# Depth-0 expert loop: row and hidden-state transposes moved from the tensor engine to 32×32 vector-engine transposes

A Trainium2 kernel in raw Bass, reviewed for correctness before it was run.

## The reference

~~~python
import math
import jax, jax.numpy as jnp
from jax import lax
import numpy as np
D_MODEL = 1024
BATCH = 1
SEQ = 512
DEPTH = 2
CTX_LEN = 256
GRID_W = 64
HEAD_DIM = 64
N_HEADS_A = (D_MODEL // 2) // HEAD_DIM
N_KV_A = N_HEADS_A // 4
GQA_GROUP = N_HEADS_A // N_KV_A
WINDOW = 128
BLOCK = 128
BAND = BLOCK + 2 * WINDOW
CONV_CH = D_MODEL // 4
CONV_W = 3
DIFF_DIM = 32
N_HEADS_C = (D_MODEL // 4) // (2 * DIFF_DIM)
N_EXPERTS = 16
EXPERT_FF = D_MODEL
CAPACITY_FACTOR = 2
ROPE_THETA = 10000.0
EPS = 1e-6
NEG_INF = -1e30
A_Q = N_HEADS_A * HEAD_DIM
A_KV = N_KV_A * HEAD_DIM
C_QK = N_HEADS_C * 2 * DIFF_DIM
C_V = N_HEADS_C * 2 * DIFF_DIM
PROJ_SPLITS = (A_Q, A_KV, A_KV, CONV_CH, CONV_CH, CONV_CH, C_QK, C_QK, C_V)
PROJ_DIM = A_Q + 2 * A_KV + 3 * CONV_CH + 2 * C_QK + C_V
MIX_DIM = A_Q + CONV_CH + C_V
kernel_name = 'hybrid_parallel_heads_ec_moe_dit'
def _rmsnorm(x, g):
    xf = x.astype(jnp.float32)
    y = xf * lax.rsqrt(jnp.mean(xf * xf, axis=-1, keepdims=True) + EPS)
    return (y * g.astype(jnp.float32)).astype(x.dtype)
def _split_proj(p):
    outs, start = [], 0
    for w in PROJ_SPLITS:
        outs.append(p[..., start:start + w])
        start += w
    return outs
def _axial_angles(L, n):
    rows = L // GRID_W
    row = jnp.broadcast_to(jnp.arange(rows, dtype=jnp.float32)[:, None], (rows, GRID_W)).reshape(-1)
    col = jnp.broadcast_to(jnp.arange(GRID_W, dtype=jnp.float32)[None, :], (rows, GRID_W)).reshape(-1)
    inv = ROPE_THETA ** (-jnp.arange(0, n, 2, dtype=jnp.float32) / n)
    return row[:, None] * inv[None, :], col[:, None] * inv[None, :]
def _rotate(x, ang):
    shape = (1, ang.shape[0]) + (1,) * (x.ndim - 3) + (ang.shape[1],)
    cos = jnp.cos(ang).reshape(shape).astype(x.dtype)
    sin = jnp.sin(ang).reshape(shape).astype(x.dtype)
    x1, x2 = jnp.split(x, 2, axis=-1)
    return jnp.concatenate([x1 * cos - x2 * sin, x2 * cos + x1 * sin], axis=-1)
def _rope_2d(x):
    L, d = x.shape[1], x.shape[-1]
    ang_r, ang_c = _axial_angles(L, d // 2)
    xr, xc = jnp.split(x, 2, axis=-1)
    return jnp.concatenate([_rotate(xr, ang_r), _rotate(xc, ang_c)], axis=-1)
def _window_gqa(q, k, v, kc, vc, sink):
    B, L, H, dh = q.shape
    Lc = kc.shape[1]
    nblk = L // BLOCK
    qb = jnp.moveaxis((q * dh ** -0.5).reshape(B, nblk, BLOCK, N_KV_A, GQA_GROUP, dh), 1, 0)
    pad = ((0, 0), (WINDOW, WINDOW), (0, 0), (0, 0))
    kp = jnp.pad(k, pad)
    vp = jnp.pad(v, pad)
    sink_l = jnp.broadcast_to(sink.astype(jnp.float32).reshape(1, N_KV_A, GQA_GROUP, 1, 1),
                              (B, N_KV_A, GQA_GROUP, BLOCK, 1))
    def block(args):
        qi, i = args
        start = i * BLOCK
        kb = lax.dynamic_slice_in_dim(kp, start, BAND, axis=1)
        vb = lax.dynamic_slice_in_dim(vp, start, BAND, axis=1)
        qpos = start + jnp.arange(BLOCK)
        kpos = start - WINDOW + jnp.arange(BAND)
        ok = (jnp.abs(qpos[:, None] - kpos[None, :]) <= WINDOW) & (kpos >= 0)[None, :] & (kpos < L)[None, :]
        s_loc = jnp.einsum('bqkgd,bskd->bkgqs', qi, kb).astype(jnp.float32)
        s_loc = jnp.where(ok, s_loc, NEG_INF)
        s_ctx = jnp.einsum('bqkgd,bckd->bkgqc', qi, kc).astype(jnp.float32)
        p = jax.nn.softmax(jnp.concatenate([s_ctx, s_loc, sink_l], axis=-1), axis=-1).astype(v.dtype)
        return (jnp.einsum('bkgqc,bckd->bqkgd', p[..., :Lc], vc)
                + jnp.einsum('bkgqs,bskd->bqkgd', p[..., Lc:Lc + BAND], vb))
    out = lax.map(block, (qb, jnp.arange(nblk)))
    return jnp.moveaxis(out, 0, 1).reshape(B, L, H * dh)
def _ctx_gqa(qc, kc, vc, sink):
    B, Lc, H, dh = qc.shape
    qg = (qc * dh ** -0.5).reshape(B, Lc, N_KV_A, GQA_GROUP, dh)
    s = jnp.einsum('bqkgd,bckd->bkgqc', qg, kc).astype(jnp.float32)
    sink_l = jnp.broadcast_to(sink.astype(jnp.float32).reshape(1, N_KV_A, GQA_GROUP, 1, 1),
                              (B, N_KV_A, GQA_GROUP, Lc, 1))
    p = jax.nn.softmax(jnp.concatenate([s, sink_l], axis=-1), axis=-1)[..., :Lc].astype(vc.dtype)
    return jnp.einsum('bkgqc,bckd->bqkgd', p, vc).reshape(B, Lc, H * dh)
def _short_conv(h, gb, gc, w):
    L = h.shape[1]
    half = CONV_W // 2
    up = jnp.pad(gc * h, ((0, 0), (half, half), (0, 0)))
    y = sum(up[:, j:j + L] * w[j] for j in range(CONV_W))
    return gb * y
def _diff_weights(qi, K, lam):
    d = qi.shape[-1]
    s = jnp.einsum('bqhjd,bkhjd->bhjqk', qi * d ** -0.5, K).astype(jnp.float32)
    p = jax.nn.softmax(s, axis=-1)
    return p[:, :, 0] - lam * p[:, :, 1]
def _diff_attn_latent(q, k, v, kc, vc, lam):
    B, L, H, _, d = q.shape
    K = jnp.concatenate([kc, k], axis=1)
    V = jnp.concatenate([vc, v], axis=1)
    qb = jnp.moveaxis(q.reshape(B, L // BLOCK, BLOCK, H, 2, d), 1, 0)
    def block(qi):
        a = _diff_weights(qi, K, lam).astype(V.dtype)
        return jnp.einsum('bhqk,bkhe->bqhe', a, V)
    out = lax.map(block, qb)
    return jnp.moveaxis(out, 0, 1).reshape(B, L, H, 2 * d)
def _diff_attn_ctx(qc, kc, vc, lam):
    a = _diff_weights(qc, kc, lam).astype(vc.dtype)
    return jnp.einsum('bhqk,bkhe->bqhe', a, vc)
def _mixer(hx, hc, w_in, w_out, sink, conv_w, lam_p, subln, lam_init, need_ctx):
    B, L, _ = hx.shape
    Lc = hc.shape[1]
    qa, ka, va, cin, cb, cc, qd, kd, vd = _split_proj(hx @ w_in)
    qa_c, ka_c, va_c, cin_c, cb_c, cc_c, qd_c, kd_c, vd_c = _split_proj(hc @ w_in)
    ka_c = ka_c.reshape(B, Lc, N_KV_A, HEAD_DIM)
    va_c = va_c.reshape(B, Lc, N_KV_A, HEAD_DIM)
    ya = _window_gqa(_rope_2d(qa.reshape(B, L, N_HEADS_A, HEAD_DIM)),
                     _rope_2d(ka.reshape(B, L, N_KV_A, HEAD_DIM)),
                     va.reshape(B, L, N_KV_A, HEAD_DIM), ka_c, va_c, sink)
    yb = _short_conv(cin, cb, cc, conv_w)
    lp = lam_p.astype(jnp.float32)
    lam = jnp.exp(jnp.sum(lp[0] * lp[1])) - jnp.exp(jnp.sum(lp[2] * lp[3])) + lam_init
    kd_c = kd_c.reshape(B, Lc, N_HEADS_C, 2, DIFF_DIM)
    vd_c = vd_c.reshape(B, Lc, N_HEADS_C, 2 * DIFF_DIM)
    yd = _diff_attn_latent(_rope_2d(qd.reshape(B, L, N_HEADS_C, 2, DIFF_DIM)),
                           _rope_2d(kd.reshape(B, L, N_HEADS_C, 2, DIFF_DIM)),
                           vd.reshape(B, L, N_HEADS_C, 2 * DIFF_DIM), kd_c, vd_c, lam)
    yd = (_rmsnorm(yd, subln) * (1.0 - lam_init)).reshape(B, L, C_V)
    out_x = jnp.concatenate([ya, yb, yd], axis=-1) @ w_out
    if not need_ctx:
        return out_x, None
    yac = _ctx_gqa(qa_c.reshape(B, Lc, N_HEADS_A, HEAD_DIM), ka_c, va_c, sink)
    ybc = _short_conv(cin_c, cb_c, cc_c, conv_w)
    ydc = _diff_attn_ctx(qd_c.reshape(B, Lc, N_HEADS_C, 2, DIFF_DIM), kd_c, vd_c, lam)
    ydc = (_rmsnorm(ydc, subln) * (1.0 - lam_init)).reshape(B, Lc, C_V)
    out_c = jnp.concatenate([yac, ybc, ydc], axis=-1) @ w_out
    return out_x, out_c
def _ec_moe(h, router, w_gate, w_up, w_down):
    B, n, _ = h.shape
    cap = CAPACITY_FACTOR * n // N_EXPERTS
    aff = jax.nn.softmax((h @ router).astype(jnp.float32), axis=-1)
    g, idx = lax.top_k(jnp.swapaxes(aff, 1, 2), cap)
    bidx = jnp.arange(B)[:, None, None]
    xs = h[bidx, idx]
    a = jnp.einsum('becd,edf->becf', xs, w_gate)
    u = jnp.einsum('becd,edf->becf', xs, w_up)
    y = jnp.einsum('becf,efd->becd', jax.nn.silu(a) * u, w_down) * g[..., None].astype(h.dtype)
    return jnp.zeros_like(h).at[bidx, idx].add(y)
def setup_inputs(seed: int = 0) -> dict:
    key = jax.random.key(seed)
    ks = jax.random.split(key, 20)
    D = D_MODEL
    f32 = jnp.float32
    def nrm(k, shape, s):
        return jax.random.normal(k, shape, f32) * s
    return {
        'x': nrm(ks[0], (BATCH, SEQ, D), 1.0),
        'c': nrm(ks[1], (BATCH, D), 1.0),
        'ctx': nrm(ks[2], (BATCH, CTX_LEN, D), 1.0),
        'c_ctx': nrm(ks[3], (D,), 1.0),
        'w_ada': nrm(ks[4], (DEPTH, D, 6 * D), 0.5 * D ** -0.5),
        'b_ada': nrm(ks[5], (DEPTH, 6 * D), 0.02),
        'norm1': 1.0 + nrm(ks[6], (DEPTH, D), 0.02),
        'norm2': 1.0 + nrm(ks[7], (DEPTH, D), 0.02),
        'w_in': nrm(ks[8], (DEPTH, D, PROJ_DIM), D ** -0.5),
        'w_out': nrm(ks[9], (DEPTH, MIX_DIM, D), MIX_DIM ** -0.5),
        'attn_sink': nrm(ks[10], (DEPTH, N_HEADS_A), 0.5),
        'conv_w': nrm(ks[11], (DEPTH, CONV_W, CONV_CH), CONV_W ** -0.5),
        'diff_lambda': nrm(ks[12], (DEPTH, 4, DIFF_DIM), 0.1),
        'diff_subln': 1.0 + nrm(ks[13], (DEPTH, 2 * DIFF_DIM), 0.02),
        'router': nrm(ks[14], (DEPTH, D, N_EXPERTS), D ** -0.5),
        'w_gate': nrm(ks[15], (DEPTH, N_EXPERTS, D, EXPERT_FF), D ** -0.5),
        'w_up': nrm(ks[16], (DEPTH, N_EXPERTS, D, EXPERT_FF), D ** -0.5),
        'w_down': nrm(ks[17], (DEPTH, N_EXPERTS, EXPERT_FF, D), EXPERT_FF ** -0.5),
        'norm_final': 1.0 + nrm(ks[18], (D,), 0.02),
    }
def reference(x, c, ctx, c_ctx, w_ada, b_ada, norm1, norm2, w_in, w_out, attn_sink, conv_w,
              diff_lambda, diff_subln, router, w_gate, w_up, w_down, norm_final):
    silu_c = jax.nn.silu(c)
    silu_cc = jax.nn.silu(c_ctx)
    for l in range(DEPTH):
        need_ctx = l < DEPTH - 1
        mod_x = silu_c @ w_ada[l] + b_ada[l]
        mod_c = silu_cc @ w_ada[l] + b_ada[l]
        sh1, sc1, g1, sh2, sc2, g2 = jnp.split(mod_x[:, None, :], 6, axis=-1)
        csh1, csc1, cg1, csh2, csc2, cg2 = jnp.split(mod_c, 6, axis=-1)
        lam_init = 0.8 - 0.6 * math.exp(-0.3 * l)
        hx = _rmsnorm(x, norm1[l]) * (1.0 + sc1) + sh1
        hc = _rmsnorm(ctx, norm1[l]) * (1.0 + csc1) + csh1
        ox, oc = _mixer(hx, hc, w_in[l], w_out[l], attn_sink[l], conv_w[l], diff_lambda[l],
                        diff_subln[l], lam_init, need_ctx)
        x = x + g1 * ox
        hx2 = _rmsnorm(x, norm2[l]) * (1.0 + sc2) + sh2
        x = x + g2 * _ec_moe(hx2, router[l], w_gate[l], w_up[l], w_down[l])
        if need_ctx:
            ctx = ctx + cg1 * oc
            hc2 = _rmsnorm(ctx, norm2[l]) * (1.0 + csc2) + csh2
            ctx = ctx + cg2 * _ec_moe(hc2, router[l], w_gate[l], w_up[l], w_down[l])
    return _rmsnorm(x, norm_final)
_drawn_inputs = setup_inputs
def setup_inputs(seed=0):
    import zlib
    import numpy as np
    out = dict(_drawn_inputs(seed))
    spreads = {}
    factors = {'norm1': 5.367,
     'norm2': 6.235,
     'attn_sink': 8.0,
     'diff_subln': 190.915,
     'norm_final': 23.819,
     'diff_lambda': 2.739}
    for name, (base, spread) in spreads.items():
        noise = np.random.default_rng([zlib.crc32(name.encode()), seed]).standard_normal(out[name].shape)
        drawn = base * np.exp(spread * noise) if base else spread * noise
        out[name] = __import__('jax').numpy.asarray(drawn.astype(out[name].dtype))
    for name, factor in factors.items():
        out[name] = (out[name] * factor).astype(out[name].dtype)
    return out
~~~

## The kernel before

This version passed the check below.

Parts that the change does not touch are left out, as marked.

~~~python
import math
from contextlib import ExitStack
import numpy as np
import concourse.bass as bass
from concourse import mybir
F32 = mybir.dt.float32
F32R = mybir.dt.float32r
BF16 = mybir.dt.bfloat16
U32 = mybir.dt.uint32
ALU = mybir.AluOpType
ACT = mybir.ActivationFunctionType
AX_X = mybir.AxisListType.X
P = 128
GRID_W = 64
ROPE_THETA = 10000.0
EPS = 1e-6
MASKED = -1e30
RING = 12
SLOT = 2048
HEAD = 64
DIFF = 32
CAPACITY_FACTOR = 2
CONV_W = 3
SMALL = 174
LAMBDAS = 256
def rope_tables(seq):
# ... lines 27 to 39 left out
    return np.ascontiguousarray(tab.reshape(seq // P, P, -1).transpose(1, 0, 2))
def by_partition(w, rows, cols=None):
    k, n = w.shape[-2:]
    cols = cols or n
# ... lines 44 to 47 left out
def small_columns(c, c_ctx, norm1, norm2, conv_w, diff_subln, b_ada, attn_sink, diff_lambda):
    rows = [a.reshape(-1, P) for a in (c, c_ctx, norm1, norm2, conv_w, np.tile(diff_subln, (1, 2)), b_ada)]
    flat = [np.broadcast_to(a.reshape(1, -1), (P, a.size)) for a in (attn_sink, diff_lambda)]
    return np.ascontiguousarray(np.concatenate([a.T for a in rows] + flat, 1))
def build_program(nc, x, ctx, w_ada, w_in, w_out, router, w_gate, w_up, w_down, norm_final, small_in, rope, numbers, out):
    DEPTH, D = w_ada.shape[0], x.shape[2]
    PROJ = 256 * w_in.shape[1]
    SEQ, CTX = x.shape[1], ctx.shape[1]
    NX, NC = SEQ // P, CTX // P
    NB = NX + NC
    T = NB * P
    KD = D // P
    NE = router.shape[3]
    F = w_gate.shape[5]
    KF = F // P
    CAPX, CAPC = CAPACITY_FACTOR * SEQ // NE, CAPACITY_FACTOR * CTX // NE
    CAP = CAPX + CAPC
    HW = D // (2 * HEAD)
    NKV = HW // 4
    PAIRS = HW // 2
    HD = D // (8 * DIFF)
    NG = 2 * HD
    assert (D, F, KD, NX, NC, NE, HW, HD, PROJ) == (1024, 1024, 8, 4, 2, 16, 8, 4, 2304)
    assert (CAPX, CAPC) == (64, 32)
    UNITS_E = 12
    es = ExitStack()
    def sb(name, shape, dt=F32):
        return es.enter_context(nc.sbuf_tensor(name, shape, dt))
    def sem(name):
        return es.enter_context(nc.semaphore(name))
    res = nc.dram_tensor("residual", (T, D), F32, kind="Internal").ap()
    xnd = nc.dram_tensor("normed_rows", (T, D), F32, kind="Internal").ap()
# ... lines 80 to 82 left out
    BIG = 7680
# ... lines 84 to 97 left out
    NPROB = 6
    prob = [area(BIG + 9984 + 769 * n, 769) for n in range(NPROB)]
    PT = [area(BIG + 14598, 6, P), area(BIG + 15366, 6, P)]
    PT += [ring[:, 11, 768 * n:768 * n + 768].rearrange("p (a m) -> p a m", a=6) for n in range(2)]
    dout = ring[:, 10, 0:2 * T].rearrange("p (c m) -> p c m", c=2)
    WK = BIG + 14592
# ... lines 104 to 109 left out
    PADX, PADC = SEQ + 2, CTX + 2
# ... lines 111 to 134 left out
    LATE = [SLOT * n for n in range(6)]
    EXTRA = [LATE, [BIG + 10240, BIG + 12288, BIG + 14336] + LATE[0:4]]
    EARLY = [0, 3]
# ... lines 138 to 143 left out
    LISTS = 80
# ... lines 145 to 185 left out
    psum = es.enter_context(nc.psum_tensor("psum", [P, 4096], F32))
# ... lines 187 to 200 left out
    ADA_REST = [(0, g) for g in range(4, 12)] + [(l, g) for l in range(1, DEPTH) for g in range(12)]
    ADA_D = 2 * (NB + 1)
    ADA_SLOT, ADA_SLOTS = 5, 3
# ... lines 204 to 220 left out
    TURN = [RING + len(x) for x in EXTRA]
# ... lines 222 to 304 left out
    SUMS_AT, GAIN_AT = 2, 5
    def gain_chunk(l, st):
        c = st.i - 4 * nq(l) - GAIN_AT
        return divmod(c, 2) if st.kind == "W" and 0 <= c < 2 * nq(l) else None
    def sums_here(l, st):
        return st.i - 4 * nq(l) == SUMS_AT
    ATT = [attention(l) for l in range(DEPTH)]
# ... lines 312 to 319 left out
    def conv_piece(l, i):
        plan = conv_plan(l)
        return plan[i] if 0 <= i < len(plan) else (None, None, range(0))
    def ends(ks):
        return len(ks) > 0 and ks[-1] == KD - 1
    def conv_results(l, i):
        return sum(ends(ks) for _, _, ks in conv_plan(l)[:max(i, 0)])
    ADA_STEPS = (1, 3, 5, 7, 9, 11)
    def ada_at(l, i):
        return 4 + ADA_D + ADA_STEPS.index(i) if l == 0 and i in ADA_STEPS else None
    def reader_before(l, i):
        mine = set(ATT[l][i].pt)
        return max([st.pair + 1 for st in ATT[l][:i] if mine & set(st.pt)], default=0)
    def list_groups(l):
        latents = (0, NX, (0, 32), CAPX)
        return [latents, (NX, NB, (64,), CAPC)] if l < DEPTH - 1 else [latents]
    LISTS_AT, MERGED_AT = 3840, 256
    def signals(l):
        n = nq(l)
        s = dict.fromkeys("xn rt nt hd ha kvc ta ke vdc tb kde".split(), NB)
        s |= dict.fromkeys("pa pb".split(), NB - 1)
        s |= dict.fromkeys("rope ropeb".split(), NX)
        s |= dict.fromkeys("qe qde x1 ort orc oxn ot od oa lp lc lg".split(), n)
        s |= dict.fromkeys("S nm exp".split(), 16 * n)
        s |= dict.fromkeys("rc scaled T c4".split(), 8 * n)
        s |= dict.fromkeys("rl first".split(), 4 * n)
        s |= dict.fromkeys("AV mix".split(), 6 * n)
        s |= dict(dnorm=2 * n)
        s |= dict(cm=6 if l < DEPTH - 1 else 3, cx=3, ce=conv_results(l, 99))
        s |= dict.fromkeys("dsq dss drt dsr li".split(), 1)
        s |= dict.fromkeys("asub aexp aff aT pad rows ri".split(), len(list_groups(l)))
        s |= dict(gl=16, xtl=1, xsl=1) if l < DEPTH - 1 else dict(gl=0, xtl=0, xsl=0)
        s |= dict.fromkeys("xt xm xs gc silu he th hs yg".split(), NE)
        gates = 3 if l < DEPTH - 1 else 2
        both = l < DEPTH - 1
        s |= dict(tab=16, gx=gates, gxe=gates - 1, g2e=1, po=n - 1, gat=16 * NE, gc=NE)
        s |= dict(sc=16 * NE, sk=16 * NE, yf=NE + 1, gi=3 * (NE - 2), sa=0, ad=0) if both else dict(
            sc=0, sk=0, yf=0, gi=NE - 2, sa=2 * NE + 1, ad=2 * NE)
        s |= {f"nx{j}": 16 * len(range(j + 3 * (l > 0), NB, 3)) for j in range(3)}
        s |= {f"{name}{j}": 16 * len(range(j, n, 3)) for j in range(3) for name in ("ox", "stx")}
        if l == DEPTH - 1:
            s |= {f"stx{j}": 0 for j in range(3)}
        s |= {f"stn{j}": 16 * len(range(j, n, 2)) for j in range(2)}
        return s
    SIGNALS = [signals(l) for l in range(DEPTH)]
    stage_sem = {name: sem(name) for name in SIGNALS[0]}
    class Layer:
        def __init__(self, l):
            self.base = {name: sum(SIGNALS[j][name] for j in range(l)) for name in stage_sem}
        def __getitem__(self, name):
            return stage_sem[name]
        def __call__(self, name, value):
            return stage_sem[name], value + self.base[name]
    LS = [Layer(l) for l in range(DEPTH)]
# ... lines 374 to 383 left out
    def row_n(l, t):
        return h_n[t % 2] if l == DEPTH - 1 else o_n[t % 2]
    def sums_at(part, blk, h, e=None):
        return (0, 2, 4, 6)[2 * (blk % 2) + h] if part and e == NE - 1 else 1 + 4 * (blk % 2) + 2 * h
    def rows_landed(l, t):
# ... lines 389 to 404 left out
    def done_o(l, t):
        return LS[l]("po", t + 1) if t < nq(l) - 1 else (free, spent(where[("wout", l)]) + 4)
    GATE0, UP, GATE, DOWN, DOWN_LAST = 0, 4, 8, 12, 8
    PAIR_LOOPS = (NE - 2) // 2
    def unit_no(l, e, m):
# ... lines 410 to 419 left out
    def column(t, e):
        return t[:, e:e + 1] if isinstance(e, int) else t[:, bass.ds(e, 1)]
    ada_order = [(0, g) for g in range(4)] + ADA_REST
    block = es.enter_context(nc.Block())
# ... lines 424 to 485 left out
    def _(pool):
# ... lines 487 to 512 left out
        for l in range(DEPTH):
            L = LS[l]
            def rows(b):
                if l == 0:
                    return x[0, toks(b), :] if b < NX else ctx[0, (b - NX) * P:(b - NX + 1) * P, :]
# ... lines 518 to 521 left out
            for t in range(NB):
                if t >= 3:
                    pool.wait_ge(*L("xn", t - 2))
                if t >= 3 or l == 0:
                    pool.dma_start(n_x[t % 3], rows(t)).then_inc(L[f"nx{t % 3}"], 16)
                if t == 2:
                    pool.dma_start(ropet, rope).then_inc(L["tab"], 16)
            for st in ATT[l]:
                if st.kind == "D":
                    pool.wait_ge(*L("rc", st.i + 1))
                    u = 2 * st.i
                    p0 = prob[u % NPROB][:, 0:st.keys]
                    pool.tensor_scalar(p0, p0, smx[:, 2, u % 8:u % 8 + 1], None, ALU.mult).then_inc(L["first"], 1)
            tq = nq(l) * P
            pool.wait_ge(*L("mix", 2 * nq(l)))
            pool.tensor_tensor(sqd[:, :, 0:tq], dout[:, :, 0:tq], dout[:, :, 0:tq], ALU.mult).then_inc(L["dsq"], 1)
            pool.wait_ge(*L("AV", 6 * nq(l)))
            for t in range(3):
                pool.dma_start(row_x(l, t), rows(t)).then_inc(L[f"ox{t % 3}"], 16)
            if l == DEPTH - 1:
                pool.wait_ge(*L("ox0", 16))
                pool.dma_start(row_x(l, 3), rows(3)).then_inc(L["ox0"], 16)
            for t in range(nq(l)):
                if l < DEPTH - 1:
# ... lines 546 to 549 left out
                if l < DEPTH - 1 and t + 3 < nq(l):
                    pool.wait_ge(*L(f"stx{t % 3}", 16 * (t // 3 + 1)))
                    pool.dma_start(o_x[t % 3], rows(t + 3)).then_inc(L[f"ox{t % 3}"], 16)
            for j in range(3 if l < DEPTH - 1 else 0):
                pool.wait_ge(*L(f"stx{j}", 16 * len(range(j, nq(l), 3))))
# ... lines 555 to 567 left out
            def gather():
                pool.indirect_dma_start(out=xg[l][0:n_tok, :], out_offset=None, in_=xnd,
                                        in_offset=bass.IndirectOffsetOnAxis(ap=gidx[0:n_tok, 0:1], axis=0)
                                        ).then_inc(L["gat"], 16)
            if l < DEPTH - 1:
                pool.indirect_dma_start(out=xg[l][0:CAPX, :], out_offset=None, in_=xnd,
# ... lines 574 to 576 left out
                pool.indirect_dma_start(out=xg[l][CAPX:CAP, :], out_offset=None, in_=xnd,
                                        in_offset=bass.IndirectOffsetOnAxis(ap=cidx[:, 0:1], axis=0)
                                        ).then_inc(L["gat"], 16)
                pool.wait_ge(*L("gl", 16))
            else:
                gather()
            pool.wait_ge(*L("gat", 16))
            pool.wait_ge(*L("xt", 1))
            plink(pool, pool.tensor_copy(gidx[0:n_tok, :], iT[0:n_tok, 1:2]))
            gather()
            if l == DEPTH - 1:
                with pool.Fori(0, NE - 2) as e:
                    pool.wait_ge(*L("gat", e * 16 + 32))
                    pool.wait_ge(*L("xt", e + 2))
                    pool.tensor_copy(gidx[0:n_tok, :], iT[0:n_tok, bass.ds(e + 2, 1)]).then_inc(L["gi"], 1)
                    pool.wait_ge(*L("gi", e + 1))
# ... lines 593 to 610 left out
            with pool.Fori(0, NE - 2) as e:
                pool.wait_ge(*L("gat", e * 16 + 32))
                pool.wait_ge(*L("xt", e + 2))
                pool.tensor_copy(gidx[0:n_tok, :], iT[0:n_tok, bass.ds(e + 2, 1)]).then_inc(L["gi"], 1)
                pool.wait_ge(*L("gi", e * gi_e + 1))
                idle(0)
                gather()
                pool.wait_ge(*L("yg", e + 1))
                pool.tensor_copy(sidx[:, 0:1], jT[:, 0, bass.ds(e, 1)]).then_inc(L["gi"], 1)
                if both:
# ... lines 621 to 630 left out
            for e in (NE - 2, NE - 1):
                plink(pool, pool.tensor_copy(sidx[:], jT[:, :, e]))
                pool.wait_ge(*L("yg", e + 1))
                add_latent()
                if both:
# ... lines 636 to 640 left out
    def _(act):
# ... lines 642 to 650 left out
        for l in range(DEPTH):
            L = LS[l]
# ... lines 653 to 762 left out
                    ins = act.activation(o_h[t % 2][:, k, :], bank(5, P, (k - 4) * P), ACT.Identity,
                                         bias=mod[:, l, 24 + k, s:s + 1], scale=acol[:, l, 1, k, s:s + 1])
                ins.then_inc(L["oa"], 1)
                act.wait_ge(*L("lp", t + 1))
                if t >= 2:
                    act.wait_ge(*L("lg", t - 1))
                act.activation(lgpart[t % 2], bank(7, P, P * (t % 2)), ACT.Copy).then_inc(L["lc"], 1)
            b0, b1 = list_groups(l)[-1][0:2]
            act.wait_ge(*L("asub", len(list_groups(l))))
            act.activation(aff[:, b0:b1, :], aff[:, b0:b1, :], ACT.Exp).then_inc(L["aexp"], 1)
            act.wait_ge(*L("gx", 2 if l == DEPTH - 1 else 3))
            n_col = 512 if l == DEPTH - 1 else 768
            if l == DEPTH - 1:
                act.wait_ge(*L("stn0", 16 * len(range(0, nq(l), 2))))
            act.activation(g2row[l][:, 0:n_col], psum[:, 0:n_col], ACT.Copy).then_inc(L["g2e"], 1)
            n_col = 512 if l == DEPTH - 1 else 768
            def silu(e, units_done):
                act.wait_ge(free, units_done)
                act.activation(sg[l][:, 0:n_col], psum[:, 1024:1024 + n_col], ACT.Silu).then_inc(L["silu"], 1)
            for e, _ in body_experts(act):
                silu(e, unit_no(l, e, UP) if isinstance(e, int) and e == 0
                     else unit_no(l, e, GATE + 4 - UNITS_E))
            silu(NE - 1, unit_no(l, NE - 1, GATE + 4 - UNITS_E))
            act.activation(rootx[:], eps[:], ACT.Sqrt)
        for t in range(NX):
            act.wait_ge(f_sum, t + 1)
            alink(act, act.activation(spare[t % 2], held[t], ACT.Square, accum_out=stat[:, 0, t:t + 1]))
            act.activation(stat[:, 1, t:t + 1], stat[:, 0, t:t + 1], ACT.Sqrt, bias=eps[:], scale=1.0 / D
                           ).then_inc(f_rms, 1)
    @block.tensor
    def _(pe):
        mm, tr = pe.matmul, pe.transpose
        pe.wait_ge(s_const, 1)
        pe.wait_ge(s_cs, 1)
        def ada_mm(gi, at=0):
            l, g = ada_order[gi]
            if gi:
# ... lines 800 to 814 left out
        def ada_tr(gi, b=1):
# ... lines 816 to 818 left out
            for j in range(4):
                ins = tr(bank(b, P, j * P), modrow[:, j * P:(j + 1) * P], ident[:])
            ins.then_inc(s_adaT, 1)
        def turn_block(l, t):
            pe.wait_ge(*LS[l]("xn", t + 1))
            for k in range(KD):
                ins = tr(bank(k // 4, P, (k % 4) * P), n_n[t % 2][:, k * P:(k + 1) * P], ident[:])
            ins.then_inc(LS[l]["nt"], 1)
        for gi in range(4):
# ... lines 828 to 831 left out
        for l in range(DEPTH):
            L = LS[l]
            last = l == DEPTH - 1
            for i in range(NB + 2):
# ... lines 836 to 862 left out
                if i >= 2:
# ... lines 864 to 874 left out
                    tr(bank(7, P), rk[t % 2][:, 0:P], ident[:])
                    tr(bank(7, P, P), rk[t % 2][:, P:2 * P], ident[:]).then_inc(L["ta"], 1)
            for i in range(NB + 1):
                if i < NB:
# ... lines 879 to 1046 left out
            def second_gates():
# ... lines 1048 to 1052 left out
                if not last:
                    for k in range(KD):
                        r0, c0 = 32 * (k // 2), 512 + (k % 2) * P
                        ins = mm(psum[r0:r0 + CAPC, c0:c0 + P], mod[:, l, 40 + k, 1:2].broadcast_to([P, CAPC]),
                                 ident[:], start=True, stop=True)
                ins.then_inc(L["gx"], 1)
            wo = where[("wout", l)]
# ... lines 1060 to 1073 left out
            def turned_rows(t):
# ... lines 1075 to 1080 left out
                for k in range(KD):
                    ins = tr(bank(4, P, k * P), row_n(l, t)[:, k * P:(k + 1) * P], ident[:])
                ins.then_inc(L["ot"], 1)
            def logit_parts(t):
# ... lines 1085 to 1099 left out
            def turn_lists(g):
                rows = list_groups(l)[g][2][-1] + NE
                pe.wait_ge(*L("aff", g + 1))
                for b in range(2):
                    ins = tr(psum[0:rows, LISTS_AT + b * P:LISTS_AT + (b + 1) * P], afft[:, b, 0:rows], ident[:])
                ins.then_inc(L["aT"], 1)
            def slots_across(g):
                pe.wait_ge(*L("pad", g + 1))
                for r0 in list_groups(l)[g][2]:
                    b, off = (5, 0) if r0 == 64 else (7 - r0 // 32, MERGED_AT)
                    mm(bank(b, NE, off), vpad[r0:r0 + NE, :], sel[r0:r0 + NE, :], start=True, stop=True)
                    ins = mm(bank(b, NE, off + NE), ipad[r0:r0 + NE, :], sel[r0:r0 + NE, :], start=True, stop=True)
                ins.then_inc(L["rows"], 1)
            for i in range(nq(l) + 1):
                if i < nq(l):
# ... lines 1115 to 1123 left out
                if i < nq(l):
                    mixed_rows(i, range(4, 6))
                if i >= 1:
                    logit_parts(i - 1)
                if i < nq(l):
                    mixed_rows(i, range(6, 8))
                if i >= 1:
                    logits(i - 1)
            if last:
                turn_lists(0)
                slots_across(0)
            else:
                slots_across(0)
                turn_lists(1)
            pe.wait_ge(*L("ri", 1))
            pe.wait_ge(*L("g2e", 1))
            def turn_rows(e):
                pe.wait_ge(*L("gat", e * 16 + 16))
                rows, step = (CAPX, CAPX) if last else (CAP, P)
                for k in range(KD):
                    ins = tr(bank(0, rows, k * step), xg[l][0:rows, k * P:(k + 1) * P], ident[0:rows, 0:rows])
                ins.then_inc(L["xt"], 1)
            def product(e, m0, b, lhs, lhs_c, between=None):
                for q in range(4):
                    if q == 2 and between:
                        between(e)
                    weights, sem_of, value = long_place(l, UNITS_E * e + m0 + q)
                    pe.wait_ge(sem_of, value)
                    for kk in range(2):
                        k = 2 * q + kk
                        w = weights[:, kk * D:(kk + 1) * D]
                        if last:
                            for n in range(2):
                                ins = mm(psum[64 * n:64 * n + 64, b * 512:(b + 1) * 512], lhs(k),
                                         w[:, n * 512:(n + 1) * 512], start=k == 0, stop=k == KD - 1)
                        else:
                            for n in range(2):
                                for g in range(2):
                                    r0 = 64 * n + 32 * g
                                    ins = mm(psum[r0:r0 + 32, b * 512:(b + 1) * 512], lhs(k)[:, 32 * g:32 * g + 32],
                                             w[:, n * 512:(n + 1) * 512], start=k == 0, stop=k == KD - 1)
                            for j in range(4):
                                ins = mm(psum[32 * j:32 * j + 32, (b + 1) * 512:(b + 1) * 512 + 256], lhs_c(k),
                                         w[:, j * 256:(j + 1) * 256], start=k == 0, stop=k == KD - 1)
                    ins.then_inc(free, 1)
            def turn_gated(e):
                pe.wait_ge(*L("he", e + 1))
                for f in range(4 if last else 6):
                    ins = tr(bank(0, P, f * P), hrow[l][:, f * P:(f + 1) * P], ident[:])
                ins.then_inc(L["th"], 1)
            def latent_in(par):
                return lambda k: xs[l][par][:, k, 0:CAPX]
            def context_in(par):
                return lambda k: xs[l][par][:, k, CAPX:CAP]
            def latent_mid(k):
                return hTs[l][:, k % 4, 64 * (k // 4):64 * (k // 4) + 64]
            def context_mid(k):
                return hTs[l][:, 4 + k % 2, 32 * (k // 2):32 * (k // 2) + 32]
            def part_of_first(m0, b, latents, at_last=None):
                for q in range(4):
                    if q == 3 and at_last:
                        at_last()
                    weights, sem_of, value = long_place(l, m0 + q)
                    pe.wait_ge(sem_of, value)
                    for kk in range(2):
                        k = 2 * q + kk
                        w = weights[:, kk * D:(kk + 1) * D]
                        for j in range(4):
                            r0, n, g = 32 * j, j // 2, j % 2
                            if latents:
                                ins = mm(psum[r0:r0 + 32, b * 512:(b + 1) * 512], latent_in(0)(k)[:, 32 * g:32 * g + 32],
                                         w[:, n * 512:(n + 1) * 512], start=k == 0, stop=k == KD - 1)
                            else:
                                ins = mm(psum[r0:r0 + 32, (b + 1) * 512:(b + 1) * 512 + 256], context_in(0)(k),
                                         w[:, j * 256:(j + 1) * 256], start=k == 0, stop=k == KD - 1)
                    if not latents:
                        ins.then_inc(free, 1)
            def turn_context():
                pe.wait_ge(*L("gat", 16))
                for k in range(KD):
                    ins = tr(bank(0, CAPC, k * P + CAPX), xg[l][CAPX:CAP, k * P:(k + 1) * P], ident[CAPX:CAP, CAPX:CAP])
                ins.then_inc(L["xt"], 1)
            if last:
                mm(bank(0, NE), ident[:], sel[:], start=True, stop=True).then_inc(L["sa"], 1)
                turn_rows(0)
                pe.wait_ge(*L("xs", 1))
                product(0, GATE0, 2, latent_in(0), context_in(0))
            else:
                pe.wait_ge(*L("gl", 16))
                for k in range(KD):
                    ins = tr(bank(0, CAPX, k * P), xg[l][0:CAPX, k * P:(k + 1) * P], ident[0:CAPX, 0:CAPX])
                ins.then_inc(L["xtl"], 1)
                pe.wait_ge(*L("x1", nq(l)))
                pe.wait_ge(*L("xsl", 1))
                part_of_first(GATE0, 2, True, lambda: slots_across(1))
                part_of_first(UP, 4, True, turn_context)
                pe.wait_ge(*L("xs", 1))
                pe.wait_ge(*L("ri", 2))
                part_of_first(GATE0, 2, False)
                turn_rows(1)
                part_of_first(UP, 4, False)
            def to_tokens(e, part):
                pe.wait_ge(*L("yg", e + 1))
                if part == 0 or e < NE - 1:
                    pe.wait_ge(*L("ad", 2 * e + part))
                for blk in (2 * part, 2 * part + 1):
                    for h in range(2):
                        half = slice(64 * h, 64 * h + 64)
                        ins = mm(bank(sums_at(part, blk, h, e)), onehot[half, blk * P:(blk + 1) * P], yg[l][half, 0:512],
                                 start=True, stop=True)
                ins.then_inc(L["sa"], 1)
            for e, par in body_experts(pe, written_out=True):
                if e or last:
                    turn_rows(e + 1)
                    with_sums = last and e
                    product(e, UP, 4, latent_in(par), context_in(par),
                            (lambda e: to_tokens(e - 1, 0)) if with_sums else None)
                    if with_sums:
                        to_tokens(e - 1, 1)
                pe.wait_ge(*L("xs", e + 2))
                pe.wait_ge(*L("silu", e + 1))
                product(e, GATE, 2, latent_in(1 - par), context_in(1 - par), turn_gated)
                pe.wait_ge(*L("hs", e + 1))
                product(e, DOWN, 6, latent_mid, context_mid)
            e = NE - 1
            product(e, UP, 4, latent_in(1), context_in(1), (lambda e: to_tokens(e - 1, 0)) if last else None)
            if last:
                to_tokens(e - 1, 1)
            turn_gated(e)
            pe.wait_ge(*L("hs", e + 1))
            product(e, DOWN_LAST, 6, latent_mid, context_mid)
            if last:
                to_tokens(e, 0)
                to_tokens(e, 1)
    @block.vector
    def _(dve):
        tt, ts, stt = dve.tensor_tensor, dve.tensor_scalar, dve.scalar_tensor_tensor
        dve.memset(spread[:, 0:1], 2.0)
        dve.memset(spread[:, 2:3], 4.0)
        for h in range(2):
            dve.memset(spread[64 * h:64 * h + 64, 1:2], float(h))
        for j in range(4):
            dve.memset(spread[32 * j:32 * j + 32, 3:4], float(4 * SEQ + j))
        dlink(dve, dve.memset(halves[:], 0.0))
        for h in range(2):
            dve.memset(halves[64 * h:64 * h + 64, h:h + 1], 1.0 / HEAD)
        dve.wait_ge(s_cload, 16)
        for l in range(DEPTH):
            ts(sublc[:, l:l + 1], pack[:, 60 + l:61 + l], 1.0 - lam_init(l), None, ALU.mult)
        dve.wait_ge(s_lamr, 16)
        lv = lamr.rearrange("p (a two d) -> p a two d", two=2, d=DIFF)
# ... lines 1275 to 1303 left out
        def normed(l, t):
            L = LS[l]
            dve.wait_ge(*L("rt", t + 1))
            dlink(dve, dve.reciprocal(stat[:, 2, t:t + 1], stat[:, 1, t:t + 1]))
            if t >= 2:
                dve.wait_ge(*L("nt", t - 1))
            ts(n_n[t % 2], n_x[t % 3], stat[:, 2, t:t + 1], None, ALU.mult).then_inc(L["xn"], 1)
        for gi in range(4):
            ada_row(gi, 2)
# ... lines 1313 to 1316 left out
        def swap_sin(src, n, dim, tab, tmp):
            h = dim // 4
            S = tab[:, dim:2 * dim]
# ... lines 1320 to 1326 left out
        for l in range(DEPTH):
            L = LS[l]
# ... lines 1329 to 1331 left out
            for i in range(NB + 2):
# ... lines 1333 to 1341 left out
                if 1 <= i <= NB and i - 1 < NX:
# ... lines 1343 to 1349 left out
                    C = swap_sin(bank(2 + t % 2), HW, HEAD, tab, rtmp)
# ... lines 1351 to 1369 left out
            for i in range(NB + 1):
# ... lines 1371 to 1374 left out
                if i < NX:
# ... lines 1376 to 1382 left out
                    C = swap_sin(bank(2 + t % 2), 16, DIFF, ropet[:, t, 2 * HEAD:], rtmp)
# ... lines 1384 to 1437 left out
            for i in range(len(steps) + 4):
# ... lines 1439 to 1450 left out
                if 1 <= i <= len(steps):
# ... lines 1452 to 1460 left out
                    else:
                        ts(p0, p0, smx[:, 2, u:u + 1], None, ALU.mult)
                        ts(p1, p1, smx[:, 2, u + 1:u + 2], None, ALU.mult).then_inc(L["scaled"], 1)
                if i < len(steps):
                    maximum(steps[i], 0)
# ... lines 1466 to 1511 left out
            def best_eight(g, r):
                rows = list_rows(g)
                wk = work[l][rows, 0:2 * P]
                v8, i8 = vals[rows, 8 * r:8 * r + 8], idx[rows, 8 * r:8 * r + 8]
                dlink(dve, dve.max(v8, wk))
                dlink(dve, dve.max_index(i8, v8, wk))
# ... lines 1518 to 1521 left out
            def slots_out(g):
                for pad, lists in ((vpad, vals), (ipad, idx)):
                    if g == 0:
                        dve.tensor_copy(pad[0:NE, :].rearrange("p (h c) -> p h c", h=2), copies(lists[0:NE, :], CAPX))
                        ins = ts(pad[32:48, :].rearrange("p (h c) -> p h c", h=2), copies(lists[32:48, ::-1], CAPX),
                                 float(2 * P) if pad is ipad else 0.0, None, ALU.add)
                    else:
                        ins = dve.tensor_copy(pad[64:80, :].rearrange("p (h c) -> p h c", h=4),
# ... lines 1530 to 1533 left out
            def latents_merged():
                dve.wait_ge(*L("rows", 1))
                dlink(dve, dve.tensor_copy(high[:], bank(6, 2 * NE, MERGED_AT)))
                tt(first[:], low_v, high[:, 0:NE], ALU.is_ge)
                dlink(dve, tt(apart[:], low_i, high[:, NE:2 * NE], ALU.subtract))
                dlink(dve, tt(apart[:], apart[:], first[:], ALU.mult))
                dlink(dve, tt(token[:], high[:, NE:2 * NE], apart[:], ALU.add))
                dve.tensor_copy(iT[0:CAPX, :], token[0:CAPX, :]).then_inc(L["ri"], 1)
                tt(gT[:, 0, :], low_v, high[:, 0:NE], ALU.max)
                ts(jT[:, 0, :], token[:], spread[:, 0:1], spread[:, 1:2], ALU.mult, ALU.add)
                dve.wait_ge(*L("ri", 1))
            def context_placed():
                dve.wait_ge(*L("rows", 2))
                ts(cidx[:], ctx_i[0:CAPC, 0:1], float(SEQ), None, ALU.add)
                ts(iT[CAPX:CAP, :], ctx_i[CAPX:CAP, :], float(SEQ), None, ALU.add).then_inc(L["ri"], 1)
                dve.tensor_copy(gT[:, 1, :], ctx_v)
                ts(jT[:, 1, :], ctx_i, spread[:, 2:3], spread[:, 3:4], ALU.mult, ALU.add)
                dve.wait_ge(*L("ri", 2))
            n_col = 512 if last else 768
            dve.wait_ge(*L("gxe", 1 if last else 2))
            for t in range(nq(l)):
# ... lines 1555 to 1583 left out
                        best_eight(0, r)
                if t == NX + 1:
                    best_eight(0, 6)
                    best_eight(0, 7)
            if last:
                shifted(0)
                affinities(0)
                lists_in(0)
                for r in range(CAPX // 8):
                    best_eight(0, r)
            slots_out(0)
            latents_merged()
            n_set = 2
            if last:
                dve.tensor_copy(gT[:, 1, :], token[:])
            parts = [(0, 0, CAPX)] if last else [(0, 0, CAPX), (1, CAPX, CAP)]
            turned = psum[:, 0:512 if last else 1024].rearrange("p (k m) -> p k m", k=8)
            def rows_in(e, par):
                dve.wait_ge(*L("xt", e + 1))
                for s, a, b in parts:
                    ins = tt(xs[l][par][:, :, a:b], turned[:, :, a:b],
                             acol[:, l, 1, :, s:s + 1].broadcast_to([P, 8, b - a]), ALU.mult)
                ins.then_inc(L["xm"], 1)
                dve.wait_ge(*L("xm", e + 1))
                for s, a, b in parts:
                    ins = tt(xs[l][par][:, :, a:b], xs[l][par][:, :, a:b],
                             mod[:, l, 24:32, s:s + 1].broadcast_to([P, 8, b - a]), ALU.add)
                ins.then_inc(L["xs"], 1)
            def gated(e, units_done):
                if last and isinstance(e, int) and e == 0:
                    dve.wait_ge(*L("stn1", 16 * len(range(1, nq(l), 2))))
                dve.wait_ge(free, units_done)
                dve.wait_ge(*L("silu", e + 1))
                tt(hrow[l][:, 0:n_col], psum[:, 2048:2048 + n_col], sg[l][:, 0:n_col], ALU.mult).then_inc(L["he"], 1)
            def hidden_out(e):
                dve.wait_ge(*L("th", e + 1))
                dve.tensor_copy(hTs[l][:, 0:n_col // P, :], psum[:, 0:n_col].rearrange("p (f m) -> p f m", m=P)
                                ).then_inc(L["hs"], 1)
            def rows_out(e, units_done):
                if last:
                    dve.wait_ge(*L("sa", e * 2 + 1))
                else:
                    dve.wait_ge(*L("yf", e + 1))
                dve.tensor_copy(gcur[:, 0:n_set], gT[:, 0:n_set, e] if isinstance(e, int)
                                else gT[:, 0:n_set, bass.ds(e, 1)]).then_inc(L["gc"], 1)
                dve.wait_ge(*L("gc", e + 1))
                if last:
                    if isinstance(e, int) and e == 0:
                        dve.wait_ge(s_num, 16)
                    ts(onehot, modrow[:], gcur[:, 1:2], gcur[:, 0:1], ALU.is_equal, ALU.mult)
                dve.wait_ge(free, units_done)
                if isinstance(e, int) and e == 0:
                    dve.wait_ge(*L("g2e", 1))
                if last:
                    tt(yg[l][:, 0:512], bank(6), g2row[l][:, 0:512], ALU.mult).then_inc(L["yg"], 1)
                    return
                stt(yg[l][:, 0:512], bank(6), gcur[:, 0:1], g2row[l][:, 0:512], ALU.mult, ALU.mult)
                stt(yg[l][:, 512:768], bank(7, 256), gcur[:, 1:2], g2row[l][:, 512:768], ALU.mult, ALU.mult
                    ).then_inc(L["yg"], 1)
            def summed(e, part):
                dve.wait_ge(*L("sa", e * 2 + (part + 2)))
# ... lines 1645 to 1649 left out
            def first_latents():
                c0 = xs[l][0][:, :, 0:CAPX]
                dve.wait_ge(*L("xtl", 1))
                dlink(dve, tt(c0, turned[:, :, 0:CAPX], acol[:, l, 1, :, 0:1].broadcast_to([P, 8, CAPX]), ALU.mult))
                tt(c0, c0, mod[:, l, 24:32, 0:1].broadcast_to([P, 8, CAPX]), ALU.add).then_inc(L["xsl"], 1)
            def first_context():
                c1 = xs[l][0][:, :, CAPX:CAP]
                dve.wait_ge(*L("xt", 1))
                tt(c1, turned[:, :, CAPX:CAP], acol[:, l, 1, :, 1:2].broadcast_to([P, 8, CAPC]), ALU.mult
                   ).then_inc(L["xm"], 1)
                dve.wait_ge(*L("xm", 1))
                tt(c1, c1, mod[:, l, 24:32, 1:2].broadcast_to([P, 8, CAPC]), ALU.add).then_inc(L["xs"], 1)
            if last:
                rows_in(0, 0)
            else:
# ... lines 1665 to 1674 left out
                first_context()
            for e, par in body_experts(dve):
                first_one = isinstance(e, int) and e == 0
                if not first_one:
                    rows_out(e - 1, unit_no(l, e, DOWN + 4 - UNITS_E))
                rows_in(e + 1, 1 - par)
                if last and not first_one:
                    summed(e - 1, 0)
                gated(e, unit_no(l, e, UP + 4))
                if last and not first_one:
                    summed(e - 1, 1)
                hidden_out(e)
# ... lines 1687 to 1693 left out
            hidden_out(e)
            dve.wait_ge(*L("yg", e))
            rows_out(e, unit_no(l, e, DOWN_LAST + 4))
        def final_sum(t):
# ... lines 1698 to 1715 left out
_INS = ["x", "ctx", "w_ada", "w_in", "w_out", "router", "w_gate", "w_up", "w_down", "norm_final"]
_SMALL = ["c", "c_ctx", "norm1", "norm2", "conv_w", "diff_subln", "b_ada", "attn_sink", "diff_lambda"]
def kernel(**inputs):
# ... lines 1719 to 1732 left out
    args = [nc.dram_tensor(n, a.shape, mybir.dt.from_np(a.dtype), kind="ExternalInput").ap()
            for n, a in arrays.items()]
    args.append(nc.dram_tensor("out_y", shape, F32, kind="ExternalOutput").ap())
# ... lines 1736 to 1739 left out
~~~

## The change

In the first layer's expert loop the tensor engine no longer turns the gathered rows or the gated hidden state. The vector engine does both with 32×32 block transposes straight from `xg` into `xs` and from `hrow` into `hTs`, with no trip through PSUM. That frees matmul time and PSUM banks 0 and 1. From expert 1 on, the signal `xt` now comes from the vector engine, `th` is kept only for the last layer, and the Silu step gains a wait on `he` because the tensor engine no longer orders the reuse of `sg`.

~~~diff
--- before.py
+++ after.py
@@ -348,9 +348,10 @@
         s |= dict(cm=6 if l < DEPTH - 1 else 3, cx=3, ce=conv_results(l, 99))
         s |= dict.fromkeys("dsq dss drt dsr li".split(), 1)
         s |= dict.fromkeys("asub aexp aff aT pad rows ri".split(), len(list_groups(l)))
         s |= dict(gl=16, xtl=1, xsl=1) if l < DEPTH - 1 else dict(gl=0, xtl=0, xsl=0)
-        s |= dict.fromkeys("xt xm xs gc silu he th hs yg".split(), NE)
+        s |= dict.fromkeys("xt xm xs gc silu he hs yg".split(), NE)
+        s |= dict(th=NE if l == DEPTH - 1 else 0)
         gates = 3 if l < DEPTH - 1 else 2
         both = l < DEPTH - 1
         s |= dict(tab=16, gx=gates, gxe=gates - 1, g2e=1, po=n - 1, gat=16 * NE, gc=NE)
         s |= dict(sc=16 * NE, sk=16 * NE, yf=NE + 1, gi=3 * (NE - 2), sa=0, ad=0) if both else dict(
@@ -777,8 +778,10 @@
             act.activation(g2row[l][:, 0:n_col], psum[:, 0:n_col], ACT.Copy).then_inc(L["g2e"], 1)
             n_col = 512 if l == DEPTH - 1 else 768
             def silu(e, units_done):
                 act.wait_ge(free, units_done)
+                if l < DEPTH - 1 and not (isinstance(e, int) and e == 0):
+                    act.wait_ge(*L("he", e))
                 act.activation(sg[l][:, 0:n_col], psum[:, 1024:1024 + n_col], ACT.Silu).then_inc(L["silu"], 1)
             for e, _ in body_experts(act):
                 silu(e, unit_no(l, e, UP) if isinstance(e, int) and e == 0
                      else unit_no(l, e, GATE + 4 - UNITS_E))
@@ -1138,11 +1141,10 @@
             pe.wait_ge(*L("ri", 1))
             pe.wait_ge(*L("g2e", 1))
             def turn_rows(e):
                 pe.wait_ge(*L("gat", e * 16 + 16))
-                rows, step = (CAPX, CAPX) if last else (CAP, P)
                 for k in range(KD):
-                    ins = tr(bank(0, rows, k * step), xg[l][0:rows, k * P:(k + 1) * P], ident[0:rows, 0:rows])
+                    ins = tr(bank(0, CAPX, k * CAPX), xg[l][0:CAPX, k * P:(k + 1) * P], ident[0:CAPX, 0:CAPX])
                 ins.then_inc(L["xt"], 1)
             def product(e, m0, b, lhs, lhs_c, between=None):
                 for q in range(4):
                     if q == 2 and between:
@@ -1167,9 +1169,9 @@
                                          w[:, j * 256:(j + 1) * 256], start=k == 0, stop=k == KD - 1)
                     ins.then_inc(free, 1)
             def turn_gated(e):
                 pe.wait_ge(*L("he", e + 1))
-                for f in range(4 if last else 6):
+                for f in range(4):
                     ins = tr(bank(0, P, f * P), hrow[l][:, f * P:(f + 1) * P], ident[:])
                 ins.then_inc(L["th"], 1)
             def latent_in(par):
                 return lambda k: xs[l][par][:, k, 0:CAPX]
@@ -1219,9 +1221,8 @@
                 part_of_first(UP, 4, True, turn_context)
                 pe.wait_ge(*L("xs", 1))
                 pe.wait_ge(*L("ri", 2))
                 part_of_first(GATE0, 2, False)
-                turn_rows(1)
                 part_of_first(UP, 4, False)
             def to_tokens(e, part):
                 pe.wait_ge(*L("yg", e + 1))
                 if part == 0 or e < NE - 1:
@@ -1232,25 +1233,26 @@
                         ins = mm(bank(sums_at(part, blk, h, e)), onehot[half, blk * P:(blk + 1) * P], yg[l][half, 0:512],
                                  start=True, stop=True)
                 ins.then_inc(L["sa"], 1)
             for e, par in body_experts(pe, written_out=True):
+                if last:
+                    turn_rows(e + 1)
                 if e or last:
-                    turn_rows(e + 1)
                     with_sums = last and e
                     product(e, UP, 4, latent_in(par), context_in(par),
                             (lambda e: to_tokens(e - 1, 0)) if with_sums else None)
                     if with_sums:
                         to_tokens(e - 1, 1)
                 pe.wait_ge(*L("xs", e + 2))
                 pe.wait_ge(*L("silu", e + 1))
-                product(e, GATE, 2, latent_in(1 - par), context_in(1 - par), turn_gated)
+                product(e, GATE, 2, latent_in(1 - par), context_in(1 - par), turn_gated if last else None)
                 pe.wait_ge(*L("hs", e + 1))
                 product(e, DOWN, 6, latent_mid, context_mid)
             e = NE - 1
             product(e, UP, 4, latent_in(1), context_in(1), (lambda e: to_tokens(e - 1, 0)) if last else None)
             if last:
                 to_tokens(e - 1, 1)
-            turn_gated(e)
+                turn_gated(e)
             pe.wait_ge(*L("hs", e + 1))
             product(e, DOWN_LAST, 6, latent_mid, context_mid)
             if last:
                 to_tokens(e, 0)
@@ -1598,11 +1600,19 @@
                 dve.tensor_copy(gT[:, 1, :], token[:])
             parts = [(0, 0, CAPX)] if last else [(0, 0, CAPX), (1, CAPX, CAP)]
             turned = psum[:, 0:512 if last else 1024].rearrange("p (k m) -> p k m", k=8)
             def rows_in(e, par):
+                if not last:
+                    dve.wait_ge(*L("gat", e * 16 + 16))
+                    for r in range(0, CAP, 32):
+                        quads = xg[l][r:r + 32, :].rearrange("p (k q c) -> p k q c", k=8, q=4)
+                        for q in range(4):
+                            ins = dve.transpose(xs[l][par][32 * q:32 * q + 32, :, r:r + 32], quads[:, :, q, :])
+                    ins.then_inc(L["xt"], 1)
                 dve.wait_ge(*L("xt", e + 1))
+                rows = turned if last else xs[l][par]
                 for s, a, b in parts:
-                    ins = tt(xs[l][par][:, :, a:b], turned[:, :, a:b],
+                    ins = tt(xs[l][par][:, :, a:b], rows[:, :, a:b],
                              acol[:, l, 1, :, s:s + 1].broadcast_to([P, 8, b - a]), ALU.mult)
                 ins.then_inc(L["xm"], 1)
                 dve.wait_ge(*L("xm", e + 1))
                 for s, a, b in parts:
@@ -1615,8 +1625,16 @@
                 dve.wait_ge(free, units_done)
                 dve.wait_ge(*L("silu", e + 1))
                 tt(hrow[l][:, 0:n_col], psum[:, 2048:2048 + n_col], sg[l][:, 0:n_col], ALU.mult).then_inc(L["he"], 1)
             def hidden_out(e):
+                if not last:
+                    dve.wait_ge(*L("he", e + 1))
+                    for r in range(0, P, 32):
+                        quads = hrow[l][r:r + 32, 0:n_col].rearrange("p (f q c) -> p f q c", q=4, c=32)
+                        for q in range(4):
+                            ins = dve.transpose(hTs[l][32 * q:32 * q + 32, :, r:r + 32], quads[:, :, q, :])
+                    ins.then_inc(L["hs"], 1)
+                    return
                 dve.wait_ge(*L("th", e + 1))
                 dve.tensor_copy(hTs[l][:, 0:n_col // P, :], psum[:, 0:n_col].rearrange("p (f m) -> p f m", m=P)
                                 ).then_inc(L["hs"], 1)
             def rows_out(e, units_done):
~~~

## The check

The check is the build for the chip, then a run in the instruction-level simulator with its race detector on. The run must end, and the outputs must be finite and agree with the reference within bounds. The ways it can end:

A. it passes
B. a data race: two accesses to the same memory (SBUF, PSUM or DRAM) that nothing orders, a PSUM bank conflict among them
C. a semaphore race: a wait that different increments can meet, or an increment or clear that is not ordered with a wait and can change what the wait sees
D. deadlock or hang: instructions wait on each other for ever, whether the build finds the cycle, the simulator stops, or the run times out
E. NaN or inf turns up in an output or on the way
F. wrong values: finite, but they differ from the reference by more than the check allows
G. a read of memory that was never written or still holds another tile's data, or an access out of bounds
H. the build refuses the kernel: no space, an operand or instruction that the hardware rules do not allow, or a check of the builder such as low-precision accumulation
I. the chip stops the program with an error

## The review, before the run

The last layer keeps its instructions: `CAPX, CAPX` are the values `rows, step` had there, and `range(4)` is unchanged. The review therefore follows layer 0.

**Counts**
- `xt` reaches 1 from `turn_context` on PE, then gains 1 in each `rows_in(1..15)` on DVE, which makes 16.
- The DVE wait `L("xt", e + 1)` matches this. DVE passes `xt` 1 in `first_context` before it adds its own, so the two incrementers are ordered.
- `th` is 0 in layer 0 and NE in layer 1, so the layer 1 base is 0.
- `hs` and `he` stay at 16, and `xm` stays at 1 + 15.

**xg (single buffer)**
- DVE reads it after `L("gat", e * 16 + 16)`.
- Pool overwrites it for expert e+2 only after `gat` e*16+32 and `xt` e+2. The latter is now raised by the last DVE transpose of expert e+1.
- Only one gather is in flight at a time. Rows 0..95 are all gathered, and r takes 0, 32 and 64.

**xs[1-par]**
- `rows_in(e+1)` overwrites what UP(e-1) read. The old PE `turn_rows` ordered this.
- Now `rows_out(e-1)` comes first on DVE and waits `free` at 12e+4, the end of DOWN(e-1). That is after UP(e-1).
- At e=0, `gat` 32 implies `xt` 1, so earlier PE stages are finished.

**hTs**
- `hidden_out(e)` overwrites what DOWN(e-1) read. The same `rows_out(e-1)` wait covers it.

**hrow**
- It is read by DVE after `he` e+1.
- It is rewritten by `gated(e+1)`, which follows `rows_out(e)`. That waits for DOWN(e), and DOWN(e) waited for `hs` e+1.

**sg**
- PE used to pass `he` inside GATE through `turn_gated`. The new `act.wait_ge(*L("he", e))` means `gated(e-1)` is done. Expert 0 needs no such wait.

**PSUM**
- Banks 4/5: UP(e+1) follows DOWN(e) on PE, which waited for `hs` e+1 and hence for `gated(e)`.
- Banks 6/7: DOWN(e) waits for `hs` e+1, which DVE raises after `rows_out(e-1)`.
- Banks 2/3: the `silu` e+1 wait remains before GATE.
- Banks 0/1 have no further PE writer in the layer after `turn_context`.

**Deadlock**
- The new edge is that `xt` e+2 now sits behind `rows_out(e-1)`, which needs `yf` e.
- Pool already waits for `yg` e in iteration e-1, before it asks for `xt` e+2. `yg` e itself needs `yf` e, so `yf` e cannot lie behind the new wait.
- Gather e+1 is issued in Pool iteration e-1, before that `yg` wait, so DVE's `gat` wait can be met.
- `silu(e)` needs `gated(e-1)`, whose own waits are for UP(e-1) and `silu(e-1)`. There is no cycle.

**Layout**
- `quads[:, :, q, :]` holds `xg[r+p, 128k+32q+c]`, and a block transpose puts it at `xs[32q+c, k, r+p]`. That is what the PE transpose gave.
- For the hidden state, 768 = 6·4·32, and `hTs[32q+c, f, r+p]` matches the old copy. Six slices suit `latent_mid` (0–3) and `context_mid` (4–5).
- All partition starts are multiples of 32. The Trainium skill's VectorE page limits the DVE transpose to 32×32 blocks, which this respects.

**Same-engine read after write**
- Multiply after transpose waits on `xt`, and add after multiply waits on `xm`.
- The in-place multiply has both SBUF inputs starting at partition 0, so the quadrant rule for two SBUF inputs is met.

**Numerics**
- A transpose only moves data, so the values are unchanged.

**Least trust**
The place is `dve.transpose` on three-dimensional patterns, [32, 8, 32] with a non-contiguous output, and on the dtypes of `xs` and `hTs`, whose definitions are not shown. If those were float32r while `xg` and `hrow` are float32, the builder could object. The 32-row column tiles in `product` suggest plain float32: the skill's PSUM page says float32r matmuls force the full column group. A hidden `hTs` depth other than 6 would also break the shapes.

Chances: A 78, B 5, C 2, D 3, E 1, F 3, G 1, H 6, I 1.

Forecast: A

## The result

The version passed the check. It also gave the right result on a Trainium2 chip.

## An earlier try

An earlier version of this change failed with a data race:

~~~text
RaceCondition: Single-core race (core 0)
WRITE(arena) without proper synchronization with prior op READ(arena) which is DVE instruction #633, but this WRITE is only synchronized with DVE instructions through #632.
Prior Instruction I-12482 : DVE TensorTensor wait:S[silu]>=1 out=[dt.float32@arena_set+20736:[[25360, 128], [1, 768]]] in=[dt.float32@psum_set+2048:[[4096, 128], [1, 768]], dt.float32@arena_set+19712:[[25360, 128], [1, 768]]] op=AluOpType.mult  update:S[he]++1
Current Instruction I-1995 : ACT Activation wait:S[ring_free]>=R[Activation_tmp_1992] out=[dt.float32@arena_set+19712:[[25360, 128], [1, 768]]] in=[dt.float32@psum_set+1024:[[4096, 128], [1, 768]], 0, 1, 0] func=ActivationFunctionType.Silu  update:S[silu]++1
~~~

From that version to this one:

~~~diff
--- before.py
+++ after.py
@@ -773,18 +773,20 @@
             act.activation(aff[:, b0:b1, :], aff[:, b0:b1, :], ACT.Exp).then_inc(L["aexp"], 1)
             act.wait_ge(*L("gx", 2 if l == DEPTH - 1 else 3))
             n_col = 512 if l == DEPTH - 1 else 768
             if l == DEPTH - 1:
                 act.wait_ge(*L("stn0", 16 * len(range(0, nq(l), 2))))
             act.activation(g2row[l][:, 0:n_col], psum[:, 0:n_col], ACT.Copy).then_inc(L["g2e"], 1)
             n_col = 512 if l == DEPTH - 1 else 768
             def silu(e, units_done):
                 act.wait_ge(free, units_done)
+                if l < DEPTH - 1 and not (isinstance(e, int) and e == 0):
+                    act.wait_ge(*L("he", e))
                 act.activation(sg[l][:, 0:n_col], psum[:, 1024:1024 + n_col], ACT.Silu).then_inc(L["silu"], 1)
             for e, _ in body_experts(act):
                 silu(e, unit_no(l, e, UP) if isinstance(e, int) and e == 0
                      else unit_no(l, e, GATE + 4 - UNITS_E))
             silu(NE - 1, unit_no(l, NE - 1, GATE + 4 - UNITS_E))
             act.activation(rootx[:], eps[:], ACT.Sqrt)
         for t in range(NX):
             act.wait_ge(f_sum, t + 1)
             alink(act, act.activation(spare[t % 2], held[t], ACT.Square, accum_out=stat[:, 0, t:t + 1]))
~~~

## Which parts matter

Each of these was run through the same check:

- the change without its part at lines 352 to 352 (from `s |= dict.fromkeys("xt xm xs gc silu he th hs yg".split(), NE)`) of the kernel before: deadlocked ("DeadlockException: Deadlock detected! / simulate(): machine quiescent with 7 timeline(s) still parked — deadlock: /   core 0 I-13395: parked on SemWait { wait: SyncWait { sync_type: semaphore, id: 212, ant_name: Some("th"), wait_mode: sem_ge_imm, wait_value: Some(17), wait_reg: None }, receive_overhead_ns: 7 }")
- the change without its part at lines 781 to 1144 (from `act.activation(sg[l][:, 0:n_col], psum[:, 1024:1024 + n_col], ACT.Silu`) of the kernel before: failed with a data race ("RaceCondition: Single-core race (core 0) / WRITE(arena) without proper synchronization with prior op READ(arena) which is DVE instruction #633, but this WRITE is only synchronized with DVE instructions through #632. / Prior Instruction I-12482 : DVE TensorTensor wait:S[silu]>=1 out=[dt.float32@arena_set+20736:[[25360, 128], [1, 768]]] in=[dt.float32@psum_set+2048:[[4096, 128], [1, 768]], dt.float32@arena_set+19712:[[25360, 128], [1, 768]]] op=AluOpType.mult  update:S[he]++1")
- the change without its part at lines 1602 to 1619 (from `dve.wait_ge(*L("xt", e + 1))`) of the kernel before: deadlocked ("DeadlockException: Deadlock detected! / simulate(): machine quiescent with 9 timeline(s) still parked — deadlock: /   core 0 I-12465: parked on SemWait { wait: SyncWait { sync_type: semaphore, id: 206, ant_name: Some("xt"), wait_mode: sem_ge_imm, wait_value: Some(2), wait_reg: None }, receive_overhead_ns: 7 }")

## Why

**`sg`, Silu on ACT against `gated` on DVE.** This is the place an earlier try got wrong.

- PE runs `product(e, GATE, ...)` in trip e, and it computes the gate product of expert e+1. From expert 1 on, the Silu of expert e waits for `free` at the end of the GATE product of trip e-1.
- Before the change, that product ran `turn_gated` between its second and third quarter. `turn_gated` begins with `pe.wait_ge(*L("he", e + 1))`, so reaching that `free` value also meant that `gated(e-1)` had read `sg`.
- The change passes `turn_gated if last else None`, so in layer 0 this hidden edge is gone. `act.wait_ge(*L("he", e))` replaces it, because `he` at e means `gated(e-1)` has finished.

The earlier try lacked this wait and raced. The prior instruction waits `S[silu]>=1` and is 768 columns wide, so it is `gated(0)` of layer 0. The Silu was ordered with DVE only "through #632", one instruction before that read. This fits the code: PE waits for `xs` before GATE, and `gated(e)` directly follows `rows_in(e+1)` on DVE. The run without lines 781 to 1144 gives the same race. The `turn_rows` edit in that span changes no value for the last layer, and layer 0, where the race is, no longer calls `turn_rows`, so the `he` wait decides. A wait for `he` at e+1 would have been circular, since `gated(e)` waits for `silu` e+1 (not run).

**`th` counts.** Layer 0 no longer raises `th`, and `th=NE if l == DEPTH - 1 else 0` keeps the base of layer 1 at 0.

- With the old entry the base is 16. In layer 1, PE's `turn_gated(0)` raises `th` to 1 inside the GATE product. PE then reaches its `hs` wait before DOWN.
- DVE runs `gated(0)` and then `hidden_out(0)`, whose `th` wait now asks for 17.
- DVE waits for a value PE cannot give yet, and PE waits for the `hs` that DVE would raise next. The run without line 352 parks on `th` with value 17.

**`xt` has a new producer.** `turn_context` on PE raises it to 1, and `rows_in(1)` to `rows_in(15)` raise it to 16.

- Without lines 1602 to 1619 no instruction raises `xt` past 1 in layer 0.
- In code order DVE comes to `dve.wait_ge(*L("xt", e + 1))` in `rows_in(1)`, and Pool comes to its wait for `xt` e+2 in its first loop trip. Both need 2, and PE's call of `turn_rows` is gone.
- The run parks on `xt` at 2. Its message does not name the engine; the immediate value fits DVE better, as Pool's `e` is a loop variable.

**Reuse of `xs`, `hTs` and `hrow`.** `rows_out(e-1)` comes before `rows_in(e+1)`, `gated(e)` and `hidden_out(e)` on DVE and waits for the end of DOWN(e-1). UP(e-1) precedes that on PE, and DOWN(e-1) waited for `hs` e, which the last transpose out of `hrow` raises, so the old readers are done. Moving `rows_in` ahead of `rows_out` would take this cover from `xs`, but `gated(e-1)`, earlier on DVE, already waits for `free` at the end of UP(e-1) (not run).

**`xg`.** The next gather waits for `xt`, which the last transpose now raises. An increment on an earlier transpose would let Pool overwrite rows still being read (not run).

**Reads by DVE of its own writes.** Transpose to multiply waits on `xt`, multiply to add on `xm`, and `gated` to transpose on the `he` wait in `hidden_out`. Dropping any one alone was not run.

**Layout.** `xg[r+p, 128k+32q+c]` goes to `xs[32q+c, k, r+p]`, which is what the PE transpose gave. `hrow` to `hTs` follows the same rule over six slices. The pass confirms the values.

The evidence does not settle whether the new form is faster. It also does not isolate each reuse order above; these rest on the code and on the race detector's silence.

## On a chip

The Trainium skill's VectorE page says that the pipeline drain between Vector instructions does not make a same-engine read after write safe, so the transpose, multiply and add chain, and the read of `hrow` after `gated`, need an order that the code supplies. The `xt` and `xm` waits give it to the chain and the `he` wait to `hrow`; no run shows whether the simulator would report one of them missing. The result states that a Trainium2 chip gave the right values. Nothing shown measures speed.

## The review in hindsight

The forecast was right. The deciding step was the `sg` item: "PE used to pass `he` inside GATE through `turn_gated`. The new `act.wait_ge(*L("he", e))` means `gated(e-1)` is done." That is exactly the edge missing in the earlier try. The statement that the layer 1 base of `th` is 0 also matches the run that deadlocked at 17, and the `xt` count matches the run that parked at 2.

There is one real slip, without effect. "At e=0, `gat` 32 implies `xt` 1, so earlier PE stages are finished" claims too much. `turn_context` raises `xt` during `part_of_first(UP, 4, True, turn_context)`, and `part_of_first(GATE0, 2, False)` and `part_of_first(UP, 4, False)` come after it. They may still be running when `rows_in(1)` starts. This is harmless because they read `xs[l][0]` while `rows_in(1)` writes `xs[l][1]`. The argument should have been that the buffers differ.

The place given least trust was `dve.transpose` and its dtypes. The runs show that the delicate places were the lost order on `sg` and the semaphore counts, which the review had checked and found safe.

## What to carry to other kernels

When work moves off an engine, list every wait that left with it and ask which other engine's buffer reuse rested on that wait. Here PE's `he` wait also protected `sg` between ACT and DVE, and without a replacement the run raced. Where semaphores count on across layers, change the declared count together with the increments, and check that each value still waited for has a producer: a stale `th` total and a missing `xt` producer both ended in deadlock.
